# A change to a kernel

A Trainium2 kernel in Tile for eight cores. Each change is traced through the code before it is run; then its result is given, and at the end why.

## The inputs

From the reference program:

~~~python
D_MODEL = 2048
BATCH = 1
SEQ = 512
DEPTH = 1
NSA_HEADS = 8
NSA_KV_GROUPS = 2
NSA_HG = NSA_HEADS // NSA_KV_GROUPS
NSA_DK = 128
NSA_WIDTH = NSA_HEADS * NSA_DK
KV_W = NSA_KV_GROUPS * NSA_DK
CMP_BLOCK = 32
CMP_STRIDE = 16
SEL_BLOCK = 64
SEL_TOPN = 16
WINDOW = 512
Q_BLOCK = 128
FORCE = 1e4
NEG = -1e30
RET_HEADS = 4
RET_DK = 256
RET_DV = 256
RET_WIDTH = RET_HEADS * RET_DV
RET_CHUNK = 128
ROPE_BASE = 10000.0
GN_EPS = 1e-6
MIX_WIDTH = NSA_WIDTH + RET_WIDTH
T5_BUCKETS = 32
T5_MAX_DIST = 128
D_FF = 4 * D_MODEL
NORM_EPS = 1e-6
IN_SIZES = [NSA_WIDTH, 6 * KV_W, 3 * NSA_HEADS, RET_HEADS * RET_DK, RET_HEADS * RET_DK, RET_WIDTH, RET_WIDTH]
D_IN = sum(IN_SIZES)
IN_OFFSETS = np.cumsum(IN_SIZES)[:-1].tolist()
kernel_name = "hymba_nsa_retention_sandwich_block"
_drawn_inputs = setup_float32
def setup_float32(seed: int = 0) -> dict:
    key = jax.random.key(0)
    ks = jax.random.split(key, 20)
    f32 = jnp.float32
    def nrm(k, shape, scale):
        return jax.random.normal(k, shape, f32) * scale
    def gain(k):
        return 1.0 + nrm(k, (DEPTH, D_MODEL), 0.05)
    LDK = CMP_BLOCK * NSA_DK
    return {
        "x": nrm(ks[0], (BATCH, SEQ, D_MODEL), 1.0),
        "norm_mix_pre": gain(ks[1]),
        "w_in": nrm(ks[2], (DEPTH, D_MODEL, D_IN), D_MODEL ** -0.5),
        "cmp_pe_k": nrm(ks[3], (DEPTH, CMP_BLOCK, NSA_DK), 0.1),
        "cmp_w1_k": nrm(ks[4], (DEPTH, LDK, NSA_DK), LDK ** -0.5),
        "cmp_b1_k": nrm(ks[5], (DEPTH, NSA_DK), 0.02),
        "cmp_w2_k": nrm(ks[6], (DEPTH, NSA_DK, NSA_DK), NSA_DK ** -0.5),
        "cmp_pe_v": nrm(ks[7], (DEPTH, CMP_BLOCK, NSA_DK), 0.1),
        "cmp_w1_v": nrm(ks[8], (DEPTH, LDK, NSA_DK), LDK ** -0.5),
        "cmp_b1_v": nrm(ks[9], (DEPTH, NSA_DK), 0.02),
        "cmp_w2_v": nrm(ks[10], (DEPTH, NSA_DK, NSA_DK), NSA_DK ** -0.5),
        "t5_bias": nrm(ks[11], (T5_BUCKETS, NSA_HEADS), 0.2),
        "w_out": nrm(ks[12], (DEPTH, MIX_WIDTH, D_MODEL), MIX_WIDTH ** -0.5),
        "norm_mix_post": gain(ks[13]),
        "norm_mlp_pre": gain(ks[14]),
        "w_up": nrm(ks[15], (DEPTH, D_MODEL, D_FF), D_MODEL ** -0.5),
        "w_down": nrm(ks[16], (DEPTH, D_FF, D_MODEL), D_FF ** -0.5),
        "norm_mlp_post": gain(ks[17]),
    }
def setup_float32(seed=0):
    import zlib
    import numpy as np
    out = dict(_drawn_inputs(seed))
    spreads = {}
    factors = {'cmp_pe_k': 8.0, 'cmp_b1_k': 56.422, 'cmp_b1_v': 7.102}
    for name, (base, spread) in spreads.items():
        noise = np.random.default_rng([zlib.crc32(name.encode()), seed]).standard_normal(out[name].shape)
        drawn = base * np.exp(spread * noise) if base else spread * noise
        out[name] = __import__('jax').numpy.asarray(drawn.astype(out[name].dtype))
    for name, factor in factors.items():
        out[name] = (out[name] * factor).astype(out[name].dtype)
    return out
def setup_inputs():
    return {k: jnp.asarray(v).astype(jnp.bfloat16) for k, v in setup_float32(0).items()}
~~~

## The kernel

This version passes the check below.

~~~python
import math
from contextlib import ExitStack
import numpy as np
import ml_dtypes
import concourse.bass as bass
import concourse.tile as tile
from concourse import mybir
from concourse.replica_groups import get_cc_xor_peer_info
from concourse.kernels.custom_comms.operand import DstId, remote_transfer
BF = mybir.dt.bfloat16
F32 = mybir.dt.float32
AF = mybir.ActivationFunctionType
OP = mybir.AluOpType
AX = mybir.AxisListType
W8 = ("core_a", "core_b", "hbm")
GROUPS = [list(range(8))]
D = 2048
KT = 16
def input_shard_spec():
    return {
        "t5_bias": (None, W8),
        "w_up": (None, None, W8),
        "w_down": (None, W8, None),
    }
def _bf(a):
    return np.ascontiguousarray(np.asarray(a, np.float32).astype(ml_dtypes.bfloat16))
def _consts():
    c = {}
    c["ident"] = _bf(np.eye(128))
    c["anti"] = _bf(np.eye(128)[::-1])
    rel = 511 - np.arange(1024)
    n = np.maximum(rel, 0)
    nf = np.maximum(n, 1).astype(np.float32)
    large = 16 + (np.log(nf / np.float32(16)) / np.float32(np.log(8.0)) * np.float32(16)).astype(np.int32)
    bucket = np.where(n < 16, n, np.minimum(large, 31))
    bucket = np.where(rel < 0, 32, bucket)
    c["onehot"] = _bf(np.arange(33)[:, None] == bucket[None, :])
    f = np.arange(128)
    inv = 10000.0 ** (-2.0 * f / 256.0)
    ang = np.arange(512)[None, :] * inv[:, None]
    c["rope"] = _bf(np.concatenate([np.cos(ang), np.sin(ang)], axis=1))
    lg = np.log(1.0 - np.exp2(-5.0 - np.arange(4)))
    diff = np.arange(512)[None, :] - np.arange(128)[:, None]
    c["decay"] = _bf(np.where(diff[None] >= 0, np.exp(np.maximum(diff, 0)[None] * lg[:, None, None]), 0.0) / 16.0)
    sel = np.zeros((128, 2, 32), np.float32)
    for j in range(2):
        for p in range(128):
            sel[p, j, j * 16 + p % 16] = 1.0
    c["sel"] = _bf(sel.reshape(128, 64))
    c["gsum"] = np.ascontiguousarray((np.arange(128)[:, None] % 16 == np.arange(128)[None, :] % 16).astype(np.float32))
    c["rowok"] = np.ascontiguousarray((np.arange(128) >= 31).astype(np.float32)[:, None])
    return c
def kernel(tc, ins, outs):
    ET = mybir.EngineType
    with tc.manual_schedule(engines={ET.PE, ET.Activation, ET.DVE, ET.Pool, ET.SP}):
        _kernel(tc, ins, outs)
def _kernel(tc, ins, outs):
    nc = tc.nc
    out = outs[0]
    C = _consts()
    T = {k: nc.inline_tensor(v, name="kc_" + k) for k, v in C.items()}
    x = ins["x"]
    w_in = ins["w_in"]
    V = nc.vector
    A = nc.scalar
    G = nc.gpsimd
    MMf = nc.tensor.matmul
    TP = nc.tensor.transpose
    COL = {}
    def open_col(names_dsts):
        cx = tc.collective(replica_groups=GROUPS, shared_outs=[d for _, d in names_dsts], sems=len(names_dsts), stream="main")
        cc = cx.__enter__()
        for i, (n, d) in enumerate(names_dsts):
            COL[n] = (cc, cc.sems[i], d)
        return cx
    def send(name, src, pattern, sizes=None, a2a=False):
        cc, sem, dst = COL[name]
        kw = {"rearrange": pattern} if a2a else {"repeat": pattern, "sizes": sizes}
        inc = cc.remote_dma_broadcast_einops(dst, src, remote_sem=sem, **kw)
        cc.wait_inc(sem, inc, acquire=[dst])
    def send_pair(name, src):
        cc, sem, dst = COL[name]
        for arm in tc.SwitchCoreId([mybir.EngineType.Pool], n=128):
            to = get_cc_xor_peer_info(arm.logical, 1)
            cc.remote_dma(dst, src, remote_sem=sem, pid=to.peer_pid, routing_id=to.peer_routing_id, dma_engine_mask=to.peer_dma_mask)
        cc.wait_inc(sem, 16, acquire=[dst])
    def send_quad(name, src, slots):
        cc, sem, dst = COL[name]
        for arm in tc.SwitchCoreId([mybir.EngineType.Pool], n=128):
            tos = [get_cc_xor_peer_info(arm.logical, i) for i in range(4)]
            cc.remote_dma_fused([remote_transfer(dst_ids=[DstId(rid=to.peer_routing_id, pnc=to.peer_pid) for to in tos], dma_engine_mask=0xFFFF,
                                                 remote_sem=sem.sem, src=src, dsts=[slots[arm.logical % 4]] * 4)])
        cc.wait_inc(sem, 64, acquire=[dst])
    def after(dma, inst):
        tc.add_manual_dep(dma.ins, inst.ins.name, mybir.DependencyInfo(mybir.DependencyClass.Sync, mybir.DependencyReason.DATA), reason="pace the weight loads")
    st = ExitStack()
    with st:
        def pool(name, side=None):
            return tc.sbuf_pool(name=name, bufs=1, side=side, reuse_waits="tile")
        P = st.enter_context(pool("pers"))
        PS = st.enter_context(tc.tile_pool(name="psum", bufs=1, space=bass.MemoryType.PSUM))
        DR = st.enter_context(tc.tile_pool(name="dram", bufs=1, space=bass.MemoryType.DRAM))
        def mm():
            return PS.tile([128, 512], F32, name="mm", tag="mm", bufs=5)
        def trp(shape):
            return PS.tile(shape, BF, name="tr", tag="tr", bufs=2)
        def acc():
            return PS.tile([128, 512], F32, name="acc", tag="acc", bufs=1)
        def cp(eng, o, i):
            if eng is A:
                return A.copy(o, i)
            return eng.tensor_copy(o, i)
        warm = P.tile([128, 512], BF, name="warm")
        V.memset(warm[:], 0.0)
        eps = P.tile([128, 1], F32, name="eps")
        V.memset(eps[:], 1e-6)
        eps2 = P.tile([128, 1], F32, name="eps2")
        A.activation(eps2[:], eps[:], AF.Copy)
        ident = P.tile([128, 128], BF, name="ident")
        anti = P.tile([128, 128], BF, name="anti")
        sel = P.tile([128, 64], BF, name="sel")
        gsum = P.tile([128, 128], F32, name="gsum")
        mhalf = P.tile([128, 4], F32, name="mhalf")
        V.memset(mhalf[:], -0.5)
        wup = [P.tile([128, KT, 256], BF, name=f"wup{f}") for f in range(3)]
        wout = P.tile([128, 2, D], BF, name="wout")
        gains = {n: P.tile([128, 256], BF, name=n) for n in ("norm_mix_post", "norm_mlp_pre", "norm_mlp_post")}
        gpost, gmlp, gfin = gains["norm_mix_post"], gains["norm_mlp_pre"], gains["norm_mlp_post"]
        xs = P.tile([128, 4, 256], BF, name="xs")
        x1 = P.tile([128, 4, 256], F32, name="x1")
        ysc = [P.tile([128, 4, 512], BF, name=f"ysc{i}", tag="y", bufs=4) for i in range(4)]
        rs = [P.tile([128, D], BF, name=f"rs{t}") for t in range(4)]
        xst = ExitStack()
        X = xst.enter_context(pool("xch"))
        rb = X.tile([128, 512], F32, name="rb")
        rst = ExitStack()
        R = rst.enter_context(pool("proj", side="right"))
        xtst = ExitStack()
        XT = xtst.enter_context(pool("xtp"))
        gpre16 = R.tile([16, 128], BF, name="gpre16")
        S = nc.sync
        S.dma_start(out=gpre16[:], in_=ins["norm_mix_pre"][0, :].rearrange("(k p) -> k p", p=128))
        S.dma_start(out=ident[:], in_=T["ident"][:, :])
        xt = XT.tile([128, 4, D], BF, name="xt")
        xo = XT.tile([128, 1024], BF, name="xo")
        for t in range(4):
            S.dma_start(out=xt[:, t, 0:1024], in_=x[0, t * 128:(t + 1) * 128, 0:1024])
        pid = nc.partition_id()
        hd = pid // 2
        par = pid % 2
        qd = pid % 4
        gsl = pid // 4
        W = {n: R.tile([128, KT, 67 if n == "cmp" else (256 if n == "kq" else 128)], BF, name="w_" + n) for n in ("kv", "kq", "vr", "cmp", "qa", "gr")}
        def wsl(off, n):
            return w_in[0, :, bass.ds(off, n)].rearrange("(k p) c -> p k c", p=128)
        rope = ysc[0][:, 0:2, :].rearrange("p a b -> p (a b)")
        onehot = ysc[0][0:33, 2:4, :].rearrange("p a b -> p (a b)")
        w1 = R.tile([64, 32, 128], BF, name="w1")
        peT = R.tile([64, 32], BF, name="peT")
        tbl = R.tile([33, 1], BF, name="tbl")
        V.memset(tbl[32:33, :], -1e30)
        decay = X.tile([128, 512], BF, name="decay")
        rowok = X.tile([128, 1], F32, name="rowok")
        w2 = X.tile([128, 2, 128], BF, name="w2")
        b1 = X.tile([128, 2], BF, name="b1")
        def load_kq(h):
            S.dma_start(out=W["kq"][:, h * 8:h * 8 + 8, :], in_=w_in[0, h * 1024:(h + 1) * 1024, bass.ds(3608 - 1024 * par + hd * 256, 256)].rearrange("(k p) c -> p k c", p=128))
        load_kq(0)
        for t in range(4):
            S.dma_start(out=xt[:, t, 1024:2048], in_=x[0, t * 128:(t + 1) * 128, 1024:2048])
        for h in range(2):
            S.dma_start(out=xo[h * 64:(h + 1) * 64, :], in_=x[0, bass.ds(pid * 64, 64), h * 1024:(h + 1) * 1024])
        load_kq(1)
        S.dma_start(out=tbl[0:32, :], in_=ins["t5_bias"][:, :], allow_slow_non_contiguous=True)
        S.dma_start(out=onehot, in_=T["onehot"][:, :])
        S.dma_start(out=W["vr"][:], in_=wsl(pid * 128 + 4632, 128))
        S.dma_start(out=rope, in_=T["rope"][:, :])
        pe = R.tile([32, 64], BF, name="pe")
        for i, nm in enumerate("kv"):
            S.dma_start(out=pe[:, i * 32:(i + 1) * 32], in_=ins["cmp_pe_" + nm][0][:, bass.ds(qd * 32, 32)])
        load_kv = S.dma_start(out=W["kv"][:], in_=wsl(qd * 256 + gsl * 128 + 1536, 128))
        S.dma_start(out=anti[:], in_=T["anti"][:, :])
        S.dma_start(out=decay[:], in_=T["decay"][bass.ds(hd, 1), :, :].rearrange("o p c -> (o p) c"))
        S.dma_start(out=rowok[:], in_=T["rowok"][:, :])
        for i, nm in enumerate("kv"):
            S.dma_start(out=w2[:, i, :], in_=ins["cmp_w2_" + nm][0])
            S.dma_start(out=b1[:, i:i + 1], in_=ins["cmp_b1_" + nm][0, :].rearrange("(p o) -> p o", o=1), allow_slow_non_contiguous=True)
        identf = R.tile([128, 128], F32, name="identf")
        onesf = R.tile([128, 128], F32, name="onesf")
        gpref = R.tile([128, KT], F32, name="gpref")
        hT = R.tile([128, KT, 512], BF, name="hT")
        rbs = R.tile([128, 64], F32, name="rbs")
        rb3 = rb[:].rearrange("p (r c) -> p r c", r=8)
        xsrc1 = X.tile([128, 512], BF, name="xsrc1")
        xdst1 = X.tile([128, 4, 512], BF, name="xdst1")
        xsrh = X.tile([128, 62], BF, name="xsrh")
        xdsth = X.tile([128, 8, 62], BF, name="xdsth")
        xsrc2 = X.tile([128, 2, 512], BF, name="xsrc2")
        xdst2 = X.tile([128, 8, 1024], BF, name="xdst2")
        vsrc = X.tile([128, 4, 128], BF, name="vsrc")
        mv = X.tile([128, 4, 2], F32, name="mv")
        pst = X.tile([128, 4, 2], F32, name="pst")
        xpeer = xdst2[:, 0, :]
        col = open_col([("rb", rb3), ("kq", xpeer), ("kv", xdst1[:]), ("st", pst[:]), ("h", xdsth[:])])
        for i in range(8):
            wp = mm()
            MMf(wp[:], lhsT=warm[:, 0:128], rhs=warm[:], start=True, stop=True)
        V.memset(onesf[:], 1.0)
        V.tensor_copy(identf[:], ident[:])
        gp0 = trp([128, 16])
        TP(gp0[:], gpre16[:], ident[0:16, 0:16])
        V.tensor_copy(gpref[:], gp0[:])
        ss = R.tile([128, 1], F32, name="ss")
        hsel = R.tile([128, 64], F32, name="hsel")
        V.tensor_tensor(hsel[:], identf[:, 0:64], identf[:, 64:128], OP.add)
        junk = XT.tile([128, 1024], BF, name="junk")
        ms = R.tile([64, 1], F32, name="ms")
        dgo = R.tile([64, 64], F32, name="dgo")
        rstd = R.tile([128, 4], F32, name="rstd")
        def own1():
            g = mm()
            MMf(g[0:64, 0:1], lhsT=hsel[:], rhs=ss[:], start=True, stop=True)
            V.tensor_scalar(ms[:], g[0:64, 0:1], 1.0 / D, 1e-6, OP.mult, OP.add)
            G.tensor_tensor(ms[:], ms[:], mhalf[0:64, 0:1], OP.pow)
        def own2():
            V.tensor_scalar(dgo[:], identf[0:64, 0:64], ms[:], None, OP.mult)
            g = mm()
            MMf(g[:, 0:64], lhsT=onesf[0:64, :], rhs=dgo[:], start=True, stop=True)
            after(load_kv, V.tensor_copy(rbs[:], g[:, 0:64]))
            send("rb", rbs[:], "R p c -> S p R c")
        def xtr(t, h, eng, b0=0, b1=8, bank="tr"):
            pt = PS.tile([128, 8, 128], BF, name="xtr", tag=bank, bufs=2 if bank == "tr" else 5)
            for k in range(b0, b1):
                TP(pt[:, k, :], xt[:, t, (h * 8 + k) * 128:(h * 8 + k + 1) * 128], ident[:])
            z = slice(h * 8 + b0, h * 8 + b1)
            if eng is not A:
                eng.tensor_tensor(hT[:, z, t * 128:(t + 1) * 128], pt[:, b0:b1, :], gpref[:, z].unsqueeze(2).to_broadcast([128, b1 - b0, 128]), OP.mult)
            else:
                for k in range(b0, b1):
                    A.activation(hT[:, h * 8 + k, t * 128:(t + 1) * 128], pt[:, k, :], AF.Copy, scale=gpref[:, h * 8 + k:h * 8 + k + 1])
        def kqp(ps, k0, k1, c0=0):
            for k in range(k0, k1):
                MMf(ps[:], lhsT=W["kq"][:, k, c0:c0 + 128], rhs=hT[:, k, :], start=(k == 0), stop=(k == KT - 1))
        xtr(0, 0, V)
        xtr(1, 0, A, bank="mm")
        xtr(2, 0, V)
        xtr(3, 0, A, 5, 8, bank="mm")
        xtr(3, 0, V, 0, 5, bank="mm")
        ps_k0 = mm()
        ps_k1 = mm()
        kqp(ps_k0, 0, 3)
        xtr(0, 1, A, bank="mm")
        kqp(ps_k0, 3, 5)
        xtr(1, 1, V)
        kqp(ps_k0, 5, 8)
        xtr(2, 1, V)
        xtr(3, 1, V, bank="mm")
        A.activation(junk[:], xo[:], AF.Square, accum_out=ss[:])
        kqp(ps_k1, 0, 8, 128)
        kqp(ps_k0, 8, 10)
        own1()
        kqp(ps_k0, 10, KT)
        own2()
        kqp(ps_k1, 8, KT, 128)
        xtst.close()
        ast = ExitStack()
        E = ast.enter_context(pool("attn"))
        def proj_part(ps, n, k0, k1, c0=0, m=128):
            for k in range(k0, k1):
                MMf(ps[:m, :], lhsT=W[n][:, k, c0:c0 + m], rhs=hT[:, k, :], start=(k == 0), stop=(k == KT - 1))
        wr = R.tile([1, 1024], BF, name="wr")
        for n in range(2):
            wp = mm()
            MMf(wp[0:1, :], lhsT=tbl[:], rhs=onehot[:, n * 512:(n + 1) * 512], start=True, stop=True)
            A.copy(wr[:, n * 512:(n + 1) * 512], wp[0:1, :])
        wrd = DR.tile([1, 1024], BF, name="wrd")
        tt = X.tile([128, 896], BF, name="tt")
        wap = wrd[:]
        A.dma_start(out=wrd[:], in_=wr[:])
        ps_v = mm()
        def vproj(t):
            for k in range(KT):
                MMf(ps_v[:, t * 128:(t + 1) * 128], lhsT=hT[:, k, t * 128:(t + 1) * 128], rhs=W["vr"][:, k, :], start=(k == 0), stop=(k == KT - 1))
        for t in range(4):
            vproj(t)
        dg = E.tile([128, 4, 128], F32, name="dg")
        G.tensor_tensor(dg[:], rb[:].rearrange("p (t c) -> p t c", t=4), identf[:].unsqueeze(1).to_broadcast([128, 4, 128]), OP.mult)
        for t in range(4):
            A.activation(dg[:, t, :], dg[:, t, :], AF.Copy, accum_out=rstd[:, t:t + 1])
        raw = [ysc[3][:, i, :] for i in range(2)]
        t4 = [ysc[2][:, i, :] for i in range(4)]
        cos, sin = rope[:, 0:512], rope[:, 512:1024]
        V.tensor_tensor(raw[0], ps_k0[:], rb[:], OP.mult)
        V.tensor_tensor(t4[0], raw[0], cos, OP.mult)
        V.tensor_tensor(t4[3], raw[0], sin, OP.mult)
        V.tensor_tensor(raw[1], ps_k1[:], rb[:], OP.mult)
        V.tensor_tensor(t4[1], raw[1], sin, OP.mult)
        V.tensor_tensor(xsrc2[:, 0, :], t4[0], t4[1], OP.subtract)
        V.tensor_tensor(t4[2], raw[1], cos, OP.mult)
        last_kq = V.tensor_tensor(xsrc2[:, 1, :], t4[2], t4[3], OP.add)
        kk_ = ysc[1][:, 0:2, :]
        qq_ = ysc[1][:, 2:4, :]
        comb = ysc[1][:].rearrange("p (s a) c -> p s (a c)", s=2)
        A.copy(comb[:, bass.ds(par, 1), :], xsrc2[:].rearrange("p (o a) b -> p o (a b)", o=1))
        send_pair("kq", xsrc2[:].rearrange("p a b -> p (a b)"))
        after(S.dma_start(out=W["cmp"][:, :, 0:32], in_=wsl(pid * 32 + 1024, 32)), last_kq)
        S.dma_start(out=W["cmp"][:, :, 32:64], in_=wsl(pid * 32 + 1280, 32))
        S.dma_start(out=W["cmp"][:, :, 64:67], in_=wsl(pid * 3 + 2560, 3), allow_slow_non_contiguous=True)
        S.dma_start(out=tt[:], in_=bass.AP(tensor=wap.tensor, offset=wap.offset, ap=[[1, 128], [1, 896]]))
        S.dma_start(out=W["qa"][:], in_=wsl(pid * 128, 128))
        for t in range(4):
            last_v = A.activation(vsrc[:, t, :], ps_v[:, t * 128:(t + 1) * 128], AF.Copy, scale=rstd[:, t:t + 1])
        pp = trp([64, 32])
        TP(pp[:], pe[:], ident[0:32, 0:32])
        A.copy(peT[:], pp[:])
        V.tensor_copy(comb[:, bass.ds(1 - par, 1), :], xpeer.unsqueeze(1))
        ps_kv = mm()
        proj_part(ps_kv, "kv", 0, KT)
        last_kv = V.tensor_tensor(xsrc1[:], ps_kv[:], rb[:], OP.mult)
        send_quad("kv", xsrc1[:], [xdst1[:, u, :] for u in range(4)])
        for i, nm in enumerate("kv"):
            dma = S.dma_start(
                out=w1[i * 32:(i + 1) * 32, :, :],
                in_=ins["cmp_w1_" + nm][0].rearrange("(l d) j -> d l j", d=128)[bass.ds(qd * 32, 32), :, :],
            )
            after(dma, last_kv)
        load_gr = [S.dma_start(out=W["gr"][:, h * 8:h * 8 + 8, :], in_=w_in[0, h * 1024:(h + 1) * 1024, bass.ds(pid * 128 + 5656, 128)].rearrange("(k p) c -> p k c", p=128)) for h in range(2)]
        cmpN = E.tile([128, 4, 67], BF, name="cmpN")
        flat = E.tile([64, 32, 31], BF, name="flat")
        def compress():
            pc_ = trp([64, 512])
            for t in range(4):
                TP(pc_[:, t * 128:(t + 1) * 128], cmpN[:, t, 0:64], ident[:])
            c0 = pc_[:, :]
            srcw = bass.AP(tensor=c0.tensor, offset=c0.offset, ap=[list(c0.ap[0]), [1, 32], [16, 31]])
            V.tensor_tensor(flat[:], srcw, peT[:].unsqueeze(2).to_broadcast([64, 32, 31]), OP.add)
        qT = X.tile([128, 512], BF, name="qT")
        gat = X.tile([128, 4, 3], F32, name="gat")
        vg = E.tile([128, 2, 512], BF, name="vg")
        kvg = xdst1
        def gates():
            A.activation(gat[:], cmpN[:, :, 64:67], AF.Tanh, scale=0.5)
            G.tensor_scalar(gat[:], gat[:], 0.5, 0.5, OP.mult, OP.add)
            G.tensor_tensor(gat[:, 0, 0:1], gat[:, 0, 0:1], rowok[:], OP.mult)
        def vtr():
            pt = trp([128, 2, 512])
            for b in range(2):
                for t in range(4):
                    TP(pt[:, b, t * 128:(t + 1) * 128], kvg[:, 2 * b + 1, t * 128:(t + 1) * 128], ident[:])
            A.copy(vg[:, 0, :], pt[:, 0, :])
            V.tensor_copy(vg[:, 1, :], pt[:, 1, :])
        nmx = E.tile([128, 4, 3], F32, name="nmx")
        sm = E.tile([128, 4, 3], F32, name="sm")
        wb = E.tile([128, 4, 3], F32, name="wb")
        PB, PT = {}, {}
        oT = acc()
        oTa = X.tile([128, 512], BF, name="oTa")
        oTr = X.tile([128, 512], BF, name="oTr")
        def qk(t):
            N = 128 * (t + 1)
            PB[t] = E.tile([128, 2, 512], BF, name="pb", tag="pb", bufs=2)
            pss = []
            for b in range(2):
                ps = mm()
                MMf(ps[:, :N], lhsT=qT[:, t * 128:(t + 1) * 128], rhs=kvg[:, 2 * b, 0:N], start=True, stop=False)
                MMf(ps[:, :N], lhsT=anti[:], rhs=tt[:, 384 - 128 * t:512], start=False, stop=True)
                V.tensor_reduce(nmx[:, t, b + 1:b + 2], ps[:, :N], AX.X, OP.max, negate=True)
                A.activation(PB[t][:, b, :N], ps[:, :N], AF.Exp, bias=nmx[:, t, b + 1:b + 2], accum_out=sm[:, t, b + 1:b + 2])
        def scale(t):
            N = 128 * (t + 1)
            V.reciprocal(wb[:, t, 1:3], sm[:, t, 1:3])
            V.tensor_tensor(wb[:, t, 1:3], wb[:, t, 1:3], gat[:, t, 1:3], OP.mult)
            for b in range(2):
                V.tensor_scalar(PB[t][:, b, :N], PB[t][:, b, :N], wb[:, t, b + 1:b + 2], None, OP.mult)
        def trn(t, eng):
            N = 128 * (t + 1)
            PT[t] = E.tile([128, 2, 512], BF, name="pT", tag="pT", bufs=2)
            pt = trp([128, 2, 512])
            for b in range(2):
                for k in range(t + 1):
                    TP(pt[:, b, k * 128:(k + 1) * 128], PB[t][:, b, k * 128:(k + 1) * 128], ident[:])
            cp(eng, PT[t][:, :, :N], pt[:, :, :N])
        def pv(t):
            if t != 1:
                w_ = 256 if t == 0 else 128
                MMf(oT[:, t * 128:t * 128 + w_], lhsT=warm[:, 0:128], rhs=warm[:, 0:w_], start=True, stop=False)
            for b in range(2):
                for k in range(t + 1):
                    MMf(oT[:, t * 128:(t + 1) * 128], lhsT=vg[:, b, k * 128:(k + 1) * 128], rhs=PT[t][:, b, k * 128:(k + 1) * 128], start=False, stop=False)
        hsum = E.tile([128, 62], F32, name="hsum")
        hb = E.tile([128, 62], F32, name="hb")
        h2_ = E.tile([128, 62], F32, name="h2_")
        gl = E.tile([128, 62], BF, name="gl")
        kc = E.tile([128, 31], BF, name="kc")
        vc = E.tile([31, 128], BF, name="vc")
        pc = E.tile([128, 4, 31], F32, name="pc")
        pcb = E.tile([128, 4, 31], BF, name="pcb")
        pTc = E.tile([31, 512], BF, name="pTc")
        def gelu():
            hg = xdsth[:].rearrange("p (g u) c -> p g c u", g=2)
            V.tensor_reduce(hsum[:], hg[:, bass.ds(gsl, 1), :, :].rearrange("p g c u -> p (g c) u"), AX.X, OP.add)
            V.tensor_tensor(hb[:].rearrange("p (i n) -> p i n", i=2), hsum[:].rearrange("p (i n) -> p i n", i=2),
                            b1[:].unsqueeze(2).to_broadcast([128, 2, 31]), OP.add)
            V.tensor_tensor(h2_[:], hb[:], hb[:], OP.mult)
            V.scalar_tensor_tensor(h2_[:], h2_[:], 1.0 / 0.044715, hb[:], OP.add, OP.mult)
        def gelu2():
            A.activation(h2_[:], h2_[:], AF.Tanh, scale=0.044715 * math.sqrt(2.0 / math.pi))
        def gelu3():
            V.scalar_tensor_tensor(gl[:], h2_[:], 1.0, hb[:], OP.add, OP.mult)
        def cmpkv():
            ps = mm()
            MMf(ps[:, 0:31], lhsT=w2[:, 0, :], rhs=gl[:, 0:31], start=True, stop=True)
            A.activation(kc[:], ps[:, 0:31], AF.Copy, scale=0.5)
            ps = mm()
            MMf(ps[0:31, 0:128], lhsT=gl[:, 31:62], rhs=w2[:, 1, :], start=True, stop=True)
            A.activation(vc[:], ps[0:31, 0:128], AF.Copy, scale=0.5)
        def qkc():
            ps = mm()
            for t in range(4):
                o0 = 415 - 128 * t
                MMf(ps[:, 31 * t:31 * t + 31], lhsT=qT[:, t * 128:(t + 1) * 128], rhs=kc[:], start=True, stop=False)
                MMf(ps[:, 31 * t:31 * t + 31], lhsT=anti[:], rhs=tt[:, o0:o0 + 481:16], start=False, stop=True)
            p3 = ps[:, 0:124].rearrange("p (t n) -> p t n", t=4)
            V.tensor_reduce(nmx[:, :, 0], p3, AX.X, OP.max)
            V.tensor_tensor(pc[:], p3, nmx[:, :, 0:1].to_broadcast([128, 4, 31]), OP.subtract)
            A.activation(pc[:], pc[:], AF.Exp)
        def qkc2():
            V.tensor_reduce(sm[:, :, 0], pc[:], AX.X, OP.add)
            V.reciprocal(wb[:, :, 0], sm[:, :, 0])
            V.tensor_tensor(wb[:, :, 0], wb[:, :, 0], gat[:, :, 0], OP.mult)
            V.tensor_tensor(pcb[:], pc[:], wb[:, :, 0:1].to_broadcast([128, 4, 31]), OP.mult)
        def trnc():
            pt = trp([31, 512])
            for t in range(4):
                TP(pt[:, t * 128:(t + 1) * 128], pcb[:, t, :], ident[:])
            A.copy(pTc[:], pt[:])
        def pvc(t, eng):
            z = slice(0, 256) if t == 1 else slice(t * 128, (t + 1) * 128)
            MMf(oT[:, z], lhsT=vc[:], rhs=pTc[:, z], start=False, stop=True)
            cp(eng, oTa[:, z], oT[:, z])
        sT = [E.tile([128, 512 - 128 * m], BF, name=f"sT{m}") for m in range(4)]
        def rscore(m):
            n = 512 - 128 * m
            ps = mm()
            for f in range(2):
                MMf(ps[:, :n], lhsT=kk_[:, f, m * 128:(m + 1) * 128], rhs=qq_[:, f, m * 128:512], start=(f == 0), stop=(f == 1))
            V.tensor_tensor(sT[m][:], ps[:, :n], decay[:, :n], OP.mult)
        ORB = {}
        rr = E.tile([128, 4], F32, name="rr")
        nb = E.tile([128, 4], F32, name="nb")
        ms2 = E.tile([128, 4, 2], F32, name="ms2")
        ro = E.tile([128, 512], F32, name="ro")
        def rout():
            rp = mm()
            for t in range(4):
                z = slice(t * 128, (t + 1) * 128)
                for m in range(t + 1):
                    MMf(rp[:, z], lhsT=sT[m][:, (t - m) * 128:(t - m + 1) * 128], rhs=vsrc[:, m, :], start=(m == 0), stop=(m == t))
            for t in range(4):
                bst = E.tile([128, 6], F32, name="bst", tag="bst", bufs=4)
                V.bn_stats(bst[:], rp[:, t * 128:(t + 1) * 128])
                V.bn_aggr(mv[:, t, :], bst[:])
            A.copy(ro[:], rp[:])
            send_pair("st", mv[:])
        def rrstd():
            V.tensor_tensor(ms2[:], mv[:], pst[:], OP.add)
            V.tensor_tensor(nb[:], mv[:, :, 0], pst[:, :, 0], OP.subtract)
            V.tensor_tensor(nb[:], nb[:], nb[:], OP.mult)
            V.tensor_scalar(nb[:], nb[:], 0.25, 1e-6, OP.mult, OP.add)
            V.scalar_tensor_tensor(rr[:], ms2[:, :, 1], 0.5, nb[:], OP.mult, OP.add)
            G.tensor_tensor(rr[:], rr[:], mhalf[:, 0:4], OP.pow)
        def rrstd2():
            G.tensor_tensor(nb[:], ms2[:, :, 0], rr[:], OP.mult)
            G.tensor_scalar(nb[:], nb[:], -0.5, None, OP.mult)
        def orb(t):
            ORB[t] = E.tile([128, 128], BF, name="orb", tag="orb", bufs=4)
            G.tensor_scalar(ORB[t][:], ro[:, t * 128:(t + 1) * 128], rr[:, t:t + 1], nb[:, t:t + 1], OP.mult, OP.add)
        def rtr(t):
            pt = trp([128, 128])
            TP(pt[:], ORB[t][:], ident[:])
            V.scalar_tensor_tensor(oTr[:, t * 128:(t + 1) * 128], pt[:], 0.5, sg[:, t * 128:(t + 1) * 128], OP.mult, OP.mult)
        def wo(t):
            for n in range(4):
                last = wop(t, n)
            return last
        def wmm(t, n):
            ps = mm()
            MMf(ps[:], lhsT=oTa[:, t * 128:(t + 1) * 128], rhs=wout[:, 0, n * 512:(n + 1) * 512], start=True, stop=False)
            MMf(ps[:], lhsT=oTr[:, t * 128:(t + 1) * 128], rhs=wout[:, 1, n * 512:(n + 1) * 512], start=False, stop=True)
            return ps
        def wev(t, n, ps, eng):
            last = cp(eng, y[t][:, n * 512:(n + 1) * 512], ps[:])
            if n == 3:
                send(f"rs{t}", y[t][:], "R (S a) c -> S (R a) c", a2a=True)
            return last
        def wop(t, n, eng=None):
            return wev(t, n, wmm(t, n), eng or (A, V)[n % 2])
        N1 = {}
        def spin(n):
            ps = mm()
            for i in range(n):
                MMf(ps[:], lhsT=warm[:, 0:128], rhs=warm[:], start=True, stop=True)
        def rsum(t):
            ps = mm()
            for q in range(4):
                for e in range(2):
                    MMf(ps[q * 32:(q + 1) * 32, 0:256], lhsT=sel[:, e * 32:(e + 1) * 32],
                        rhs=rs[t][:, (2 * q + e) * 256:(2 * q + e + 1) * 256], start=(e == 0), stop=(e == 1), tile_position=(0, q * 32))
            return ps
        def sq(i, src):
            jk = P.tile([128, 256], BF, name="jk", tag="jk", bufs=1)
            s2 = P.tile([128, 1], F32, name="s2", tag="s2", bufs=4)
            A.activation(jk[:], src, AF.Square, accum_out=s2[:])
            return s2
        def rms_of(s2):
            g = mm()
            MMf(g[:, 0:1], lhsT=gsum[:], rhs=s2[:], start=True, stop=True)
            r = P.tile([128, 1], F32, name="r", tag="r", bufs=4)
            A.activation(r[:], g[:, 0:1], AF.Sqrt, bias=eps[:], scale=1.0 / D)
            return r
        def c1a(t):
            ps = rsum(t)
            tmp = P.tile([128, 256], F32, name="tmp", tag="tmp", bufs=4)
            V.tensor_tensor(tmp[:], ps[:, 0:256], gpost[:], OP.mult)
            s2 = sq(0, ps[:, 0:256])
            N1[t] = (s2, tmp)
        def c1b1(t):
            s2, tmp = N1[t]
            N1[t] = (rms_of(s2), tmp)
        def c1b(t):
            c1b1(t)
            c1b2(t)
        def c1b2(t):
            r, tmp = N1[t]
            V.reciprocal(r[:], r[:])
            V.scalar_tensor_tensor(x1[:, t, :], tmp[:], r[:], xs[:, t, :], OP.mult, OP.add)
            s2 = sq(1, x1[:, t, :])
            V.tensor_tensor(tmp[:], x1[:, t, :], gmlp[:], OP.mult)
            N1[t] = (s2, tmp)
        def c1c(t):
            s2, tmp = N1[t]
            r = rms_of(s2)
            V.reciprocal(r[:], r[:])
            h2 = P.tile([128, 256], BF, name="h2", tag="h2", bufs=4)
            N1["h2", t] = V.tensor_scalar(h2[:], tmp[:], r[:], None, OP.mult)
            send(f"ag{t}", h2[:], "R (q a) c -> S (R a) q c", {"a": 16})
        def hid():
            for i in range(2):
                hp = mm()
                for l in range(32):
                    MMf(hp[:, 0:31], lhsT=w1[i * 32:(i + 1) * 32, l, :], rhs=flat[i * 32:(i + 1) * 32, l, :], start=(l == 0), stop=(l == 31))
                hl = A.copy(xsrh[:, 31 * i:31 * i + 31], hp[:, 0:31])
            after(load_gr[1], hl)
            send("h", xsrh[:], "R p c -> S p R c")
        rscore(0)
        rscore(1)
        ps_c = mm()
        for t in range(4):
            for k in range(KT):
                MMf(ps_c[:, t * 67:(t + 1) * 67], lhsT=hT[:, k, t * 128:(t + 1) * 128], rhs=W["cmp"][:, k, :], start=(k == 0), stop=(k == KT - 1))
        V.tensor_tensor(cmpN[:], ps_c[:, 0:268].rearrange("p (t c) -> p t c", t=4), rstd[:].unsqueeze(2).to_broadcast([128, 4, 67]), OP.mult)
        rscore(2)
        rscore(3)
        ps_q = mm()
        proj_part(ps_q, "qa", 0, 8)
        compress()
        rout()
        proj_part(ps_q, "qa", 8, 11)
        hid()
        proj_part(ps_q, "qa", 11, KT)
        V.scalar_tensor_tensor(qT[:], ps_q[:], 128 ** -0.5, rb[:], OP.mult, OP.mult)
        gates()
        col.__exit__(None, None, None)
        h2flat = xdst2[:].rearrange("p r c -> p (r c)")
        H2A = [h2flat[:, t * 2048:(t + 1) * 2048].rearrange("p (q c) -> p q c", c=256) for t in range(4)]
        col = open_col([(f"rs{t}", rs[t][:]) for t in range(4)] + [(f"ag{t}", H2A[t]) for t in range(4)])
        vtr()
        qk(0)
        gelu()
        gelu2()
        qk(1)
        gelu3()
        rrstd()
        rrstd2()
        for t in range(4):
            orb(t)
        ps_g = mm()
        proj_part(ps_g, "gr", 0, 8)
        scale(0)
        cmpkv()
        proj_part(ps_g, "gr", 8, 12)
        trn(0, A)
        scale(1)
        qkc()
        proj_part(ps_g, "gr", 12, KT)
        gg = ysc[3][:, 2:4, :].rearrange("p a b -> p (a b)").bitcast(F32)
        V.tensor_tensor(gg, ps_g[:], rb[:], OP.mult)
        trn(1, A)
        qkc2()
        th = ysc[0][:, 2:4, :].rearrange("p a b -> p (a b)").bitcast(F32)
        A.activation(th, gg, AF.Tanh, scale=0.5)
        pv(0)
        pv(1)
        trnc()
        sg = X.tile([128, 512], BF, name="sg")
        V.scalar_tensor_tensor(sg[:], th, 1.0, gg, OP.add, OP.mult)
        pvc(1, A)
        rtr(0)
        rtr(1)
        qk(2)
        for i in range(2):
            S.dma_start(out=wout[:, i, :], in_=ins["w_out"][0, bass.ds(pid * 128 + 1024 * i, 128), :])
        rst.close()
        wst = ExitStack()
        WR = wst.enter_context(pool("wlate", side="right"))
        wup.append(WR.tile([128, KT, 256], BF, name="wup3"))
        wdn = WR.tile([128, 8, D], BF, name="wdn")
        def load_up(f):
            r = []
            for kh in range(2):
                r.append(S.dma_start(out=wup[f][:, kh * 8:kh * 8 + 8, :], in_=ins["w_up"][0, kh * 1024:(kh + 1) * 1024, f * 256:(f + 1) * 256].rearrange("(k p) c -> p k c", p=128)))
            return r
        def load_dn(f):
            return S.dma_start(out=wdn[:, f, :], in_=ins["w_down"][0, f * 128:(f + 1) * 128, :])
        load_up(0)
        S.dma_start(out=sel[:], in_=T["sel"][:, :])
        S.dma_start(out=gsum[:], in_=T["gsum"][:, :])
        for n, tl in gains.items():
            gap = ins[n][:, :]
            S.dma_start(out=tl[:], in_=bass.AP(tensor=gap.tensor, offset=gap.offset, ap=[[256, 8], [0, 16], [1, 256]]))
        for q in range(8):
            S.dma_start(out=xs[q * 16:(q + 1) * 16, :, :],
                        in_=x[0].rearrange("(t s a) c -> s a t c", t=4, a=16)[bass.ds(pid, 1), :, :, q * 256:(q + 1) * 256].rearrange("o a t c -> (o a) t c"))
        y = [P.tile([128, D], BF, name=f"y{t}", tag="y", bufs=4) for t in range(4)]
        wo(0)
        scale(2)
        wop(1, 0)
        wop(1, 1)
        trn(2, A)
        wop(1, 2)
        y1last = wop(1, 3)
        for dma in load_up(1):
            after(dma, y1last)
        pv(2)
        pvc(2, A)
        rtr(2)
        qk(3)
        wop(2, 0, V)
        wop(2, 1, V)
        c1a(0)
        A.activation(eps2[:], sm[:, 3, 2:3], AF.Sqrt)
        ps22 = wmm(2, 2)
        ps23 = wmm(2, 3)
        c1b1(0)
        scale(3)
        wev(2, 2, ps22, A)
        wev(2, 3, ps23, V)
        c1a(1)
        c1b2(0)
        trn(3, V)
        spin(4)
        c1b(1)
        spin(3)
        c1c(0)
        pv(3)
        c1c(1)
        for dma in load_up(2):
            after(dma, N1["h2", 1])
        pvc(3, A)
        rtr(3)
        wop(3, 0)
        wop(3, 1)
        ast.close()
        lst = ExitStack()
        L = lst.enter_context(pool("late"))
        wop(3, 2)
        wop(3, 3)
        h2T = [L.tile([128, KT, 256], BF, name=f"h2T{h}") for h in range(2)]
        def h2tr(t, engs):
            h, j = t // 2, t % 2
            for g2 in range(2):
                pt = trp([128, 8, 128])
                for kk in range(8):
                    k = g2 * 8 + kk
                    TP(pt[:, kk, :], H2A[t][:, k // 2, (k % 2) * 128:(k % 2 + 1) * 128], ident[:])
                r = cp(engs[g2], h2T[h][:, g2 * 8:g2 * 8 + 8, j * 128:(j + 1) * 128], pt[:])
            return r
        h2tr(0, (V, A))
        lasth = h2tr(1, (V, A))
        for dma in load_up(3):
            after(dma, lasth)
        uT = [L.tile([128, 8, 256], BF, name=f"uT{h}") for h in range(2)]
        def up(h, f):
            ps = mm()
            for k in range(KT):
                MMf(ps[:, 0:256], lhsT=wup[f // 2][:, k, (f % 2) * 128:(f % 2 + 1) * 128], rhs=h2T[h][:, k, :], start=(k == 0), stop=(k == KT - 1))
            rl = L.tile([128, 256], F32, name="rl", tag="rl", bufs=2)
            a = A.activation(rl[:], ps[:, 0:256], AF.Relu)
            V.tensor_tensor(uT[h][:, f, :], rl[:], ps[:, 0:256], OP.mult)
            if h == 0:
                after(load_dn(f), a)
        def down(t, n):
            h, j = t // 2, t % 2
            ps = mm()
            for f in range(8):
                MMf(ps[:], lhsT=uT[h][:, f, j * 128:(j + 1) * 128], rhs=wdn[:, f, n * 512:(n + 1) * 512], start=(f == 0), stop=(f == 7))
            if t == 3 and n == 3:
                cp(A, y[t][:, 1536:1792], ps[:, 0:256])
                cp(V, y[t][:, 1792:2048], ps[:, 256:512])
                send("rs3b", y[t][:, 1536:2048], "R (S a) c -> S (R a) c", a2a=True)
                return
            cp((A, V)[n % 2], y[t][:, n * 512:(n + 1) * 512], ps[:])
            if t == 3 and n == 2:
                send("rs3", y[t][:, 0:1536], "R (S a) c -> S (R a) c", a2a=True)
            elif n == 3:
                send(f"rs{t}", y[t][:], "R (S a) c -> S (R a) c", a2a=True)
        def c2a(t):
            ps = rsum(t)
            tmp = P.tile([128, 256], F32, name="tmp", tag="tmp", bufs=4)
            if t == 3:
                s2 = sq(0, ps[:, 0:256])
            V.tensor_tensor(tmp[:], ps[:, 0:256], gfin[:], OP.mult)
            if t < 3:
                s2 = sq(0, ps[:, 0:256])
            N1[t] = (s2, tmp)
        def c2b(t):
            s2, tmp = N1[t]
            r = rms_of(s2)
            V.reciprocal(r[:], r[:])
            fo = P.tile([128, 256], BF, name="fo", tag="h2", bufs=4)
            V.scalar_tensor_tensor(fo[:], tmp[:], r[:], x1[:, t, :], OP.mult, OP.add)
            rows = out[0, t * 128:(t + 1) * 128, :].rearrange("p (q c) -> p q c", c=256)
            if t < 3:
                send(f"ag{t}", fo[:], "R (q a) c -> S (R a) q c", {"a": 16})
                S.dma_start(out=rows, in_=H2A[t])
            else:
                send("ag3", fo[0:64, :], "R (q a) c -> S (R a) q c", {"a": 16})
                send("ag3b", fo[64:128, :], "R (q a) c -> S (R a) q c", {"a": 16})
                S.dma_start(out=rows[:, 0:4, :], in_=H2A[t][:, 0:4, :])
                A.dma_start(out=rows[:, 4:8, :], in_=H2A[t][:, 4:8, :])
        up(0, 0)
        up(0, 1)
        c1a(2)
        up(0, 2)
        c1a(3)
        c1b(2)
        up(0, 3)
        c1b(3)
        c1c(2)
        up(0, 4)
        c1c(3)
        up(0, 5)
        up(0, 6)
        up(0, 7)
        h2tr(2, (V, A))
        h2tr(3, (V, A))
        col.__exit__(None, None, None)
        col = open_col([(f"rs{t}", rs[t][:]) for t in range(3)] + [("rs3", rs[3][:, 0:1536]), ("rs3b", rs[3][:, 1536:2048])]
                       + [(f"ag{t}", H2A[t]) for t in range(3)] + [("ag3", H2A[3][:, 0:4, :]), ("ag3b", H2A[3][:, 4:8, :])])
        for f in range(8):
            up(1, f)
        for n in range(4):
            down(0, n)
        for n in range(4):
            down(1, n)
            if n == 1:
                c2a(0)
            if n == 2:
                c2b(0)
        for n in range(4):
            down(2, n)
            if n == 1:
                c2a(1)
            if n == 2:
                c2b(1)
        for n in range(4):
            down(3, n)
            if n == 1:
                c2a(2)
            if n == 2:
                c2b(2)
        c2a(3)
        c2b(3)
        col.__exit__(None, None, None)
        wst.close()
        lst.close()
        xst.close()
~~~

## The check

Each version is built for the chip and then run in the instruction-level simulator with its race detector on. The run must end, and the outputs must be finite and agree with the reference within bounds. A version can fail by a data race, a semaphore race, a deadlock, NaN or inf, wrong values, a read of memory that it has not written, or a refusal by the build. The simulator fills memory that was never written with NaN and refuses most reads of bytes that still belong to an earlier tile. Tile gives a tile its slot at its first write; tiles of one tag take their slots in the order in which the code first writes them, while other ready work may be reordered; a deadlock over slots is found when the kernel is built.

## Change 1, to the kernel above

~~~diff
--- before.py
+++ after.py
@@ -47,7 +47,7 @@
         for p in range(128):
             sel[p, j, j * 16 + p % 16] = 1.0
     c["sel"] = _bf(sel.reshape(128, 64))
-    c["gsum"] = np.ascontiguousarray((np.arange(128)[:, None] % 16 == np.arange(128)[None, :] % 16).astype(np.float32))
+    c["gsum"] = np.ascontiguousarray((np.arange(128)[:, None] % 16 == np.arange(128)[None, :] % 16).astype(np.float32) / D)
     c["rowok"] = np.ascontiguousarray((np.arange(128) >= 31).astype(np.float32)[:, None])
     return c
 def kernel(tc, ins, outs):
@@ -512,11 +512,15 @@
             s2 = P.tile([128, 1], F32, name="s2", tag="s2", bufs=4)
             A.activation(jk[:], src, AF.Square, accum_out=s2[:])
             return s2
-        def rms_of(s2):
+        def rms_of(s2, eng):
             g = mm()
             MMf(g[:, 0:1], lhsT=gsum[:], rhs=s2[:], start=True, stop=True)
             r = P.tile([128, 1], F32, name="r", tag="r", bufs=4)
-            A.activation(r[:], g[:, 0:1], AF.Sqrt, bias=eps[:], scale=1.0 / D)
+            if eng is A:
+                A.activation(r[:], g[:, 0:1], AF.Sqrt, bias=eps[:])
+            else:
+                V.tensor_scalar(r[:], g[:, 0:1], 1e-6, None, OP.add)
+                G.tensor_tensor(r[:], r[:], mhalf[:, 0:1], OP.pow)
             return r
         def c1a(t):
             ps = rsum(t)
@@ -524,26 +528,30 @@
             V.tensor_tensor(tmp[:], ps[:, 0:256], gpost[:], OP.mult)
             s2 = sq(0, ps[:, 0:256])
             N1[t] = (s2, tmp)
-        def c1b1(t):
+        def c1b1(t, eng=A):
             s2, tmp = N1[t]
-            N1[t] = (rms_of(s2), tmp)
-        def c1b(t):
-            c1b1(t)
-            c1b2(t)
-        def c1b2(t):
+            N1[t] = (rms_of(s2, eng), tmp)
+        def c1b2(t, eng=A):
             r, tmp = N1[t]
-            V.reciprocal(r[:], r[:])
+            if eng is A:
+                V.reciprocal(r[:], r[:])
             V.scalar_tensor_tensor(x1[:, t, :], tmp[:], r[:], xs[:, t, :], OP.mult, OP.add)
             s2 = sq(1, x1[:, t, :])
             V.tensor_tensor(tmp[:], x1[:, t, :], gmlp[:], OP.mult)
             N1[t] = (s2, tmp)
-        def c1c(t):
-            s2, tmp = N1[t]
-            r = rms_of(s2)
-            V.reciprocal(r[:], r[:])
+        def c1b(t):
+            c1b1(t)
+            c1b2(t)
+        def c1c2(t, eng=A):
+            r, tmp = N1[t]
+            if eng is A:
+                V.reciprocal(r[:], r[:])
             h2 = P.tile([128, 256], BF, name="h2", tag="h2", bufs=4)
             N1["h2", t] = V.tensor_scalar(h2[:], tmp[:], r[:], None, OP.mult)
             send(f"ag{t}", h2[:], "R (q a) c -> S (R a) q c", {"a": 16})
+        def c1c(t):
+            c1b1(t)
+            c1c2(t)
         def hid():
             for i in range(2):
                 hp = mm()
@@ -589,25 +597,24 @@
         scale(0)
         cmpkv()
         proj_part(ps_g, "gr", 8, 12)
+        qkc()
+        scale(1)
         trn(0, A)
-        scale(1)
-        qkc()
         proj_part(ps_g, "gr", 12, KT)
+        trn(1, A)
+        qkc2()
+        pv(0)
+        trnc()
         gg = ysc[3][:, 2:4, :].rearrange("p a b -> p (a b)").bitcast(F32)
         V.tensor_tensor(gg, ps_g[:], rb[:], OP.mult)
-        trn(1, A)
-        qkc2()
         th = ysc[0][:, 2:4, :].rearrange("p a b -> p (a b)").bitcast(F32)
         A.activation(th, gg, AF.Tanh, scale=0.5)
-        pv(0)
         pv(1)
-        trnc()
         sg = X.tile([128, 512], BF, name="sg")
         V.scalar_tensor_tensor(sg[:], th, 1.0, gg, OP.add, OP.mult)
         pvc(1, A)
         rtr(0)
         rtr(1)
-        qk(2)
         for i in range(2):
             S.dma_start(out=wout[:, i, :], in_=ins["w_out"][0, bass.ds(pid * 128 + 1024 * i, 128), :])
         rst.close()
@@ -633,48 +640,41 @@
                         in_=x[0].rearrange("(t s a) c -> s a t c", t=4, a=16)[bass.ds(pid, 1), :, :, q * 256:(q + 1) * 256].rearrange("o a t c -> (o a) t c"))
         y = [P.tile([128, D], BF, name=f"y{t}", tag="y", bufs=4) for t in range(4)]
         wo(0)
-        scale(2)
-        wop(1, 0)
-        wop(1, 1)
-        trn(2, A)
-        wop(1, 2)
-        y1last = wop(1, 3)
+        y1last = wo(1)
         for dma in load_up(1):
             after(dma, y1last)
+        qk(2)
+        c1a(0)
+        scale(2)
+        c1b1(0, G)
+        trn(2, A)
         pv(2)
         pvc(2, A)
         rtr(2)
+        c1b2(0, G)
+        wop(2, 0)
+        wop(2, 1)
+        c1a(1)
+        c1b1(0, G)
         qk(3)
-        wop(2, 0, V)
-        wop(2, 1, V)
-        c1a(0)
-        A.activation(eps2[:], sm[:, 3, 2:3], AF.Sqrt)
-        ps22 = wmm(2, 2)
-        ps23 = wmm(2, 3)
-        c1b1(0)
+        wop(2, 2)
+        wop(2, 3)
+        c1b1(1, G)
+        c1c2(0, G)
+        c1b2(1, G)
         scale(3)
-        wev(2, 2, ps22, A)
-        wev(2, 3, ps23, V)
-        c1a(1)
-        c1b2(0)
-        trn(3, V)
-        spin(4)
-        c1b(1)
-        spin(3)
-        c1c(0)
+        trn(3, A)
+        c1b1(1, G)
         pv(3)
-        c1c(1)
+        pvc(3, A)
+        rtr(3)
+        c1c2(1, G)
         for dma in load_up(2):
             after(dma, N1["h2", 1])
-        pvc(3, A)
-        rtr(3)
-        wop(3, 0)
-        wop(3, 1)
+        wo(3)
         ast.close()
         lst = ExitStack()
         L = lst.enter_context(pool("late"))
-        wop(3, 2)
-        wop(3, 3)
         h2T = [L.tile([128, KT, 256], BF, name=f"h2T{h}") for h in range(2)]
         def h2tr(t, engs):
             h, j = t // 2, t % 2
@@ -685,20 +685,26 @@
                     TP(pt[:, kk, :], H2A[t][:, k // 2, (k % 2) * 128:(k % 2 + 1) * 128], ident[:])
                 r = cp(engs[g2], h2T[h][:, g2 * 8:g2 * 8 + 8, j * 128:(j + 1) * 128], pt[:])
             return r
+        uT = [L.tile([128, 8, 256], BF, name=f"uT{h}") for h in range(2)]
+        def up(h, f, c0=0, c1=256):
+            ps = mm()
+            z = slice(c0, c1)
+            for k in range(KT):
+                MMf(ps[:, z], lhsT=wup[f // 2][:, k, (f % 2) * 128:(f % 2 + 1) * 128], rhs=h2T[h][:, k, z], start=(k == 0), stop=(k == KT - 1))
+            rl = L.tile([128, 256], F32, name="rl", tag="rl", bufs=2)
+            a = A.activation(rl[:, z], ps[:, z], AF.Relu)
+            V.tensor_tensor(uT[h][:, f, z], rl[:, z], ps[:, z], OP.mult)
+            if h == 0 and c1 == 256:
+                after(load_dn(f), a)
         h2tr(0, (V, A))
+        A.activation(eps2[:], eps[:], AF.Sqrt)
+        for f in range(3):
+            up(0, f, 0, 128)
         lasth = h2tr(1, (V, A))
         for dma in load_up(3):
             after(dma, lasth)
-        uT = [L.tile([128, 8, 256], BF, name=f"uT{h}") for h in range(2)]
-        def up(h, f):
-            ps = mm()
-            for k in range(KT):
-                MMf(ps[:, 0:256], lhsT=wup[f // 2][:, k, (f % 2) * 128:(f % 2 + 1) * 128], rhs=h2T[h][:, k, :], start=(k == 0), stop=(k == KT - 1))
-            rl = L.tile([128, 256], F32, name="rl", tag="rl", bufs=2)
-            a = A.activation(rl[:], ps[:, 0:256], AF.Relu)
-            V.tensor_tensor(uT[h][:, f, :], rl[:], ps[:, 0:256], OP.mult)
-            if h == 0:
-                after(load_dn(f), a)
+        for f in range(3):
+            up(0, f, 128, 256)
         def down(t, n):
             h, j = t // 2, t % 2
             ps = mm()
@@ -725,7 +731,7 @@
             N1[t] = (s2, tmp)
         def c2b(t):
             s2, tmp = N1[t]
-            r = rms_of(s2)
+            r = rms_of(s2, A)
             V.reciprocal(r[:], r[:])
             fo = P.tile([128, 256], BF, name="fo", tag="h2", bufs=4)
             V.scalar_tensor_tensor(fo[:], tmp[:], r[:], x1[:, t, :], OP.mult, OP.add)
@@ -738,10 +744,7 @@
                 send("ag3b", fo[64:128, :], "R (q a) c -> S (R a) q c", {"a": 16})
                 S.dma_start(out=rows[:, 0:4, :], in_=H2A[t][:, 0:4, :])
                 A.dma_start(out=rows[:, 4:8, :], in_=H2A[t][:, 4:8, :])
-        up(0, 0)
-        up(0, 1)
         c1a(2)
-        up(0, 2)
         c1a(3)
         c1b(2)
         up(0, 3)
~~~

### Trace

1. The hunks in order.
 - `gsum` constant: divided by `D`, same shape [128,128] fp32.
 - `rms_of(s2, eng)`: a second branch on DVE and Pool; touches `g` (tag mm), `r` (tag r), `mhalf`.
 - `c1b1`, `c1b2`, `c1b`, `c1c2`, `c1c`: redefined with `eng`; touch `N1`, `x1`, tags s2, tmp, h2 and sends `ag{t}`.
 - Attention middle: `qkc`, `scale(1)`, `trn`, `qkc2`, `pv(0)`, `trnc` reordered; `qk(2)` leaves. Touches `PB`, `PT`, `oT`, `ps_g`.
 - `wo(0)` to `wo(3)`: new interleaving; `spin` calls and one `eps2` Sqrt removed; `ast.close()` after all of `wo(3)`.
 - `up`: moved earlier, with column bounds; f 0..2 run in two halves.
 - `c2b`: `rms_of(s2, A)`. Three `up` calls removed from the later list.

2. `gsum`: the comparison gives 0/1 in float32, and the division by the int 2048 keeps float32, so entries are 2^-11 exactly. `gsum` is read only in `rms_of`. Does every caller still scale once? The ACT branch has `A.activation(r[:], g[:, 0:1], AF.Sqrt, bias=eps[:])` with no scale: sqrt(sum/2048 + 1e-6), the same number as before. The DVE branch adds 1e-6 and Pool raises to -0.5. `c2b` passes A. Scaling happens once everywhere.

3. Operand legality of the new branch. `V.tensor_scalar(r[:], g[:, 0:1], 1e-6, None, OP.add)` reads PSUM on DVE and writes SBUF fp32. `G.tensor_tensor(r[:], r[:], mhalf[:, 0:1], OP.pow)` has SBUF operands only, [128,1] each; the Trainium skill's PSUM page bars GpSimd from PSUM, and `g` never reaches it. `mhalf` is [128,4], written over 128 partitions by `V.memset(mhalf[:], -0.5)` near the start. The DVE-to-Pool-to-DVE dependencies on `r` are ordinary tile dependencies with generated semaphores. Closed.

4. Is the reciprocal applied exactly once? With G, `r` is already the inverse root and `if eng is A: V.reciprocal` is skipped. The calls pair up: t=0 has `c1b1(0, G)`, `c1b2(0, G)`, `c1b1(0, G)`, `c1c2(0, G)`; t=1 the same with `(1, G)`. For t=2,3, `c1b` and `c1c` use the default A on both halves. `c2b` takes A and keeps its own reciprocal. No mixed pair.

5. The contents of `N1[t]`. t=0: `c1a` stores (s2,tmp); `c1b1` stores (r,tmp); `c1b2` stores (s2,tmp); `c1b1` stores (r,tmp); `c1c2` reads (r,tmp). t=1 has the same order: `c1a(1)` after `wop(2, 1)`, `c1b1(1, G)` after `wop(2, 3)`, `c1b2(1, G)`, `c1b1(1, G)` after `trn(3, A)`, then `c1c2(1, G)`. The key `("h2", 1)` exists before `after(dma, N1["h2", 1])`. Types agree at each read.

6. Slots of the small tags, 4 each. s2 is written as: c1a(0) slot 0, c1b2(0) slot 1, c1a(1) slot 2, c1b2(1) slot 3, then c1a(2) slot 0. Slot 0's last reader is the first `c1b1(0)`, long before. c1a(3) takes slot 1, whose reader is the second `c1b1(0)`; c1b2(2) takes slot 2, c1b2(3) slot 3, all read by then. r: first c1b1(0), second c1b1(0), first c1b1(1), second c1b1(1), then t=2; the first is dead at `c1b2(0)`, the others before t=2. tmp has four owners, t=0..3; c2a(0) follows `c1c2(0)`. h2 likewise. No old tile is read after its successor's first write.

7. Attention middle. `ps_g` is live over cmpkv's two mm tiles and qkc's one: four of five banks. `gg` then frees it; between `qkc` and `gg` no mm tile is taken. `qkc` needs `kc` from `cmpkv`, earlier. `qkc2` reads `pc` from `qkc`; `trnc` reads `pcb` from `qkc2`; `pvc(1, A)` reads `pTc` from `trnc`. `rtr(0)` reads `sg`, written just before `pvc(1, A)`. `gg` and `th` live in `ysc[3]` and `ysc[0]`; both are consumed by `sg` before `wo(0)` first writes tag y. Order holds.

8. PB and PT, 2 slots each. qk(0), qk(1) fill PB; qk(2) reuses PB[0]'s slot after `trn(0, A)`; qk(3) reuses PB[1]'s after `trn(1, A)`. trn(2) reuses PT[0]'s slot after `pv(0)`, trn(3) PT[1]'s after `pv(1)`. Nothing earlier is read later.

9. Written bits of `oT`. `pv(0)` starts with `start=True` over columns 0:256; `trnc` between `pv(0)` and `pv(1)` writes a tr bank, not this one. `pvc(1)` closes 0:256. `pv(2)` issues `start=True` on 256:384, clearing the bank's bits; could a partial sum in 0:256 be lost? The Trainium skill's PSUM page says bits are cleared, not data, and no further matmul adds to 0:256. `pv(3)` comes after `pvc(2, A)`. Closed.

10. `qk(2)` now follows `rst.close()`. Does it read the closed pool? It reads `qT`, `tt` (X), `kvg`, which is `xdst1` (X), and `anti` (P); it writes `PB`, `nmx`, `sm` (E, open until `ast.close()`). None is in `proj`. The second collective's destinations are `rs` and `H2A` (in `xdst2`), so incoming `ag` data does not touch `xdst1`.

11. Output projection operands. `wo(1)` needs `pvc(1)`, `rtr(1)`; `wop(2, 0)` follows `pvc(2, A)`, `rtr(2)`; `wo(3)` follows `pvc(3, A)`, `rtr(3)`. `y1last = wo(1)` is an instruction because `wo` returns `last` from `wev`. y tiles are first written 0,1,2,3.

12. Can the sends deadlock across cores? The order is rs0, rs1, rs2, ag0, ag1, rs3. `c1a(0)` needs peers' rs0 from `wo(0)`; `c1a(1)` needs rs1 from `wo(1)`, both sent earlier. Pool's `pow` sits behind earlier sends; even if their waits block Pool, peers' matching sends precede the same point in the same program. Every dependence of these sends points backward in code order, so no cycle forms among them. Each semaphore still has one send per collective.

13. Halved `up`. `up(0, f, 0, 128)` reads `h2T[0][:, k, 0:128]`: exactly the columns `h2tr(0)` writes (j=0), over both `g2` halves, so k 0..15. Weights: f=0,1 use `wup[0]`, f=2 uses `wup[1]`, columns 0:128, both loaded earlier. `rl[:, z]` and `ps[:, z]` are written and read with the same z. Then `h2tr(1)` writes columns 128:256 and the second pass reads those. `uT[0][:, f, :]` becomes complete for f=0..2; f=3..7 come from the remaining calls with the default 256 columns.

14. `load_dn`: the condition `h == 0 and c1 == 256` fires once per f, in the second half for f=0..2 and in the full call for f=3..7, so all eight `wdn` rows are loaded. SP order is load_up(2), load_up(3) behind `lasth`, then load_dn(0) behind an ACT instruction that follows `lasth`. None of these SP waits points forward; `up(0, 6)` finds `wup[3]` requested before it.

15. `A.activation(eps2[:], eps[:], AF.Sqrt)` reads an initialised tile and writes one nobody reads. `ast.close()` after `wo(3)` leaves E's last readers, `pv(3)` and `pvc(3, A)`, ahead of the L tiles. No tag is added and no tile is enlarged, so space does not grow.

16. Weighing: no fault was found. The riskiest new access is the half-width `up` before `h2tr(1)`, closed by `h2T[h][:, k, z]` matching the `j * 128` columns that `h2tr(0)` writes; next is the split root, closed by the matching `eng` in each pair. The forecast is a pass.

Verdict before the run: it passes the check (chance of passing: 90 in 100).

### Result

The version passed the check.

## Why change 1 passed

A near version deadlocked:

~~~text
concourse.bass_interp.DeadlockException: Deadlock detected!
Core 0, ins I-1520, BassTilePoolBoundary (release boundary of pool attn) from kernel.py::675 deadlocked waiting for instruction I-1548, InstActivation from kernel.py::700 to complete in instruction I-1520
Core 0, ins I-1520, BassTilePoolBoundary (release boundary of pool attn) from kernel.py::675 deadlocked waiting for instruction I-2443, BassTileRelease from test.py::544 to start in instruction I-1520
[cut]
~~~

From that version to this one:

~~~diff
--- before.py
+++ after.py
@@ -698,5 +698,5 @@
                 after(load_dn(f), a)
         h2tr(0, (V, A))
-        A.activation(eps2[:], sm[:, 3, 2:3], AF.Sqrt)
+        A.activation(eps2[:], eps[:], AF.Sqrt)
         for f in range(3):
             up(0, f, 0, 128)
~~~

The easiest place to break is the moved table-warming activation. The change drops `A.activation(eps2[:], sm[:, 3, 2:3], AF.Sqrt)` from the stretch before `ast.close()` and issues `A.activation(eps2[:], eps[:], AF.Sqrt)` after `h2tr(0, (V, A))`. By then pool `attn` has been closed and the `late` pool opened. `eps` comes from `P`, the pool `pers`, which stays open, so nothing in `attn` is touched after its close.

The near version differed only in its operand, `sm[:, 3, 2:3]`, and `sm` is an `E` tile of `attn`. Its message says the release boundary of pool `attn`, I-1520, waits for the `InstActivation` I-1548 to complete and for the `BassTileRelease` I-2443 to start. The hunk starts at line 698, so the one differing line is line 700, the line that the message gives for I-1548: I-1548 is that Sqrt. I-2443 is likely the release of `sm`; the message names neither tile. The activation follows `h2tr(0)`, which writes `h2T` in pool `late`, opened after the close, so the boundary waits on work likely queued behind it.

The rule, from the message and the code, is that a tile must not be accessed after its pool closes by an instruction queued behind work on a pool opened on its bytes since. In the kernel before the change the same `sm` read stood ahead of `ast.close()`, and that position protected it. The pass settles nothing about the chip.

The trace in hindsight. The forecast was right. Step 15 decided it, but only partly: it asked whether `eps` was initialised and whether `eps2` has readers, not which pool `eps` belongs to, although it treated `ast.close()` in the next sentence. Step 15 is also false where it says "E's last readers, `pv(3)` and `pvc(3, A)`": `rtr(3)` follows them and transposes `ORB[3]`, an `E` tile. It too precedes `ast.close()`, so the conclusion stands. Step 16 names the half-width `up` as the riskiest access, while the near run shows the Sqrt operand to be the fragile one. The pass settles the simulator's view of the reordered slots and half-width writes.

To carry over. When an instruction is moved past the close of a tile pool, check that every operand, even one read only to warm an activation table, comes from a pool still open there.
